# A change to a kernel

A Trainium2 kernel in raw Bass. Each change is traced through the code before it is run; then its result is given, and at the end why.

## The inputs

From the reference program:

~~~python
D_MODEL = 1024
BATCH = 1
SEQ = 1024
DEPTH = 2
POOL_WIDTH = 512
POOL_WINDOWS = (2, 4, 8, 16)
POOL_GROUP = POOL_WIDTH // len(POOL_WINDOWS)
CONV_WIDTH = 512
CONV_K = 3
AB_IN = 2 * POOL_WIDTH + 4 * CONV_WIDTH
AB_MIX = POOL_WIDTH + CONV_WIDTH
MLA_HEADS = 16
QK_NOPE = 64
QK_ROPE = 32
V_HEAD = 64
Q_LORA = 768
KV_LORA = 256
QK_HEAD = QK_NOPE + QK_ROPE
MLA_WIDTH = MLA_HEADS * V_HEAD
C_IN = Q_LORA + KV_LORA + QK_ROPE + MLA_WIDTH
ROPE_THETA = 10000.0
Q_BLOCK = 128
EPS = 1e-6
N_EVEN = (DEPTH + 1) // 2
N_ODD = DEPTH // 2
kernel_name = "hybrid_pool_shortconv_mla_trunk"
_drawn_inputs = setup_inputs
def setup_inputs(seed: int = 0) -> dict:
    key = jax.random.key(seed)
    ks = jax.random.split(key, 17)
    nrm = jax.random.normal
    f32 = jnp.float32
    x = nrm(ks[0], (BATCH, SEQ, D_MODEL), f32)
    offset = jax.random.randint(ks[1], (BATCH, 1), 0, 1024, dtype=jnp.int32)
    positions = (offset + jnp.arange(SEQ, dtype=jnp.int32)[None, :]).astype(jnp.int32)
    return {
        "x": x,
        "positions": positions,
        "norm_ab": 1.0 + 0.02 * nrm(ks[2], (N_EVEN, D_MODEL), f32),
        "w_in_ab": nrm(ks[3], (N_EVEN, D_MODEL, AB_IN), f32) * D_MODEL ** -0.5,
        "pool_w": nrm(ks[4], (N_EVEN, len(POOL_WINDOWS), POOL_GROUP, POOL_GROUP), f32) * POOL_GROUP ** -0.5,
        "pool_scale": 1.0 + 0.1 * nrm(ks[5], (N_EVEN, POOL_WIDTH), f32),
        "conv_w": nrm(ks[6], (N_EVEN, CONV_K, CONV_WIDTH), f32) * CONV_K ** -0.5,
        "w_out_ab": nrm(ks[7], (N_EVEN, AB_MIX, D_MODEL), f32) * AB_MIX ** -0.5,
        "norm_c": 1.0 + 0.02 * nrm(ks[8], (N_ODD, D_MODEL), f32),
        "w_in_c": nrm(ks[9], (N_ODD, D_MODEL, C_IN), f32) * D_MODEL ** -0.5,
        "q_lat_norm": 1.0 + 0.02 * nrm(ks[10], (N_ODD, Q_LORA), f32),
        "w_uq": nrm(ks[11], (N_ODD, Q_LORA, MLA_HEADS * QK_HEAD), f32) * Q_LORA ** -0.5,
        "kv_lat_norm": 1.0 + 0.02 * nrm(ks[12], (N_ODD, KV_LORA), f32),
        "w_ukv": nrm(ks[13], (N_ODD, KV_LORA, MLA_HEADS * (QK_NOPE + V_HEAD)), f32) * KV_LORA ** -0.5,
        "q_head_norm": 1.0 + 0.02 * nrm(ks[14], (N_ODD, QK_HEAD), f32),
        "k_head_norm": 1.0 + 0.02 * nrm(ks[15], (N_ODD, QK_HEAD), f32),
        "w_out_c": nrm(ks[16], (N_ODD, MLA_WIDTH, D_MODEL), f32) * MLA_WIDTH ** -0.5,
    }
def setup_inputs(seed=0):
    import zlib
    import numpy as np
    out = dict(_drawn_inputs(seed))
    spreads = {}
    factors = {'norm_ab': 3.122,
     'norm_c': 8.0,
     'q_lat_norm': 8.0,
     'kv_lat_norm': 8.0,
     'q_head_norm': 8.0,
     'k_head_norm': 8.0}
    for name, (base, spread) in spreads.items():
        noise = np.random.default_rng([zlib.crc32(name.encode()), seed]).standard_normal(out[name].shape)
        drawn = base * np.exp(spread * noise) if base else spread * noise
        out[name] = __import__('jax').numpy.asarray(drawn.astype(out[name].dtype))
    for name, factor in factors.items():
        out[name] = (out[name] * factor).astype(out[name].dtype)
    return out
~~~

## The kernel

This version passes the check below. Parts that the changes do not touch are left out, as marked.

~~~python
from contextlib import ExitStack
import concourse.bass as bass
import numpy as np
from concourse import mybir
F32 = mybir.dt.float32
F32R = mybir.dt.float32r
I32 = mybir.dt.int32
F16 = mybir.dt.float16
ACT = mybir.ActivationFunctionType
ALU = mybir.AluOpType
AX_X = mybir.AxisListType.X
P = 128
BANK = 512
S = 1024
D = 1024
NT = S // P
NK = D // P
WINDOWS = (2, 4, 8, 16)
GROUPS = len(WINDOWS)
MIX = 512
AB_IN = 6 * MIX
CONV_K = 3
HEADS, NOPE, ROPE, VH = 16, 64, 32, 64
QKH = NOPE + ROPE
HALF = ROPE // 2
Q_LORA, KV_LORA = 768, 256
KQ, KKV = Q_LORA // P, KV_LORA // P
# ... lines 28 to 37 left out
BLK = 2 * P
# ... lines 39 to 43 left out
KVG, QG = HPG * (NOPE + VH), HPG * QKH
GROUP_W = KKV * KVG + KQ * QG
def f32(ap):
    return ap.bitcast(F32)
def by_tile(dram):
    return dram.rearrange("(t p) c -> p t c", p=P)
class Chain:
    def __init__(self, eng, sem, base=0):
        self.eng, self.sem, self.base, self.n = eng, sem, base, 0
    def __call__(self, ins):
        self.n += 1
        ins.then_inc(self.sem, 1)
        self.eng.wait_ge(self.sem, self.base + self.n)
# ... lines 57 to 60 left out
        link(nc.vector.tensor_tensor(t, y, y, ALU.mult))
        link(nc.vector.scalar_tensor_tensor(t, t, -0.5, x, ALU.mult, ALU.mult))
        link(nc.vector.scalar_tensor_tensor(y, t, 1.5, y, ALU.add, ALU.mult))
def three_passes(nc, out, w_hi, w_lo, a_hi, a_lo, first, last):
    nc.tensor.matmul(out, w_hi, a_hi, start=first, stop=False)
    nc.tensor.matmul(out, w_hi, a_lo, start=False, stop=False)
    return nc.tensor.matmul(out, w_lo, a_hi, start=False, stop=last)
def phase(nc, name):
    ctx = ExitStack()
    def sb(n, shape, dt=F32):
        return ctx.enter_context(nc.sbuf_tensor(f"{name}_{n}", shape, dt))
    def ps(n, shape):
        return ctx.enter_context(nc.psum_tensor(f"{name}_{n}", shape, F32))
# ... lines 74 to 80 stand in the diff
        w_at = nc.sbuf_base
        w = sb("w", [P, FIRST, NK, P])
        w_lo = nc.alloc_sbuf_tensor_at("mix_w_lo", [P, FIRST, NK, P], F32R, offset=w_at)
        w_hi = sb("w_hi", [P, FIRST, NK, P], F32R)
        pw = sb("pw", [P, GROUPS, P])
        pw_hi = sb("pw_hi", [P, P], F32R)
        pw_lo = sb("pw_lo", [P, P], F32R)
        scl = sb("scl", [P, GROUPS])
        cw = sb("cw", [P, CONV_K, GROUPS])
        u = sb("u", [P, S])
        za = sb("za", [P, S])
        hb = sb("hb", [P, S])
        bb = sb("bb", [P, S])
# ... lines 94 to 97 left out
        d_lo_at = nc.sbuf_base
        d_lo = sb("d_lo", [P, S], F32R)
        ones = nc.alloc_sbuf_tensor_at("mix_ones", [P, P], F32, offset=d_lo_at)
        rstd_all = sb("rstd_all", [P, S])
        count = sb("count", [P, max(WINDOWS)])
        inv = sb("inv", [P, max(WINDOWS)])
        head = sb("head", [P, max(WINDOWS)])
        gam = sb("gam", [P, NK])
        ms = sb("ms", [P, NT])
        rstd = sb("rstd", [P, NT])
        tmp = sb("tmp", [P, NT])
        x_sb = y
# ... lines 110 to 115 stand in the diff
        act_squared, pool_squared, added = sem("act_squared"), sem("pool_squared"), sem("added")
        summed, spread_ready, spread, rstd_set = sem("summed"), sem("spread_ready"), sem("spread"), sem("rstd_set")
        small = [sem(f"small{n}") for n in range(3)]
        hi_done, lo_done, proj_ready, evacuated = sem("hi_done"), sem("lo_done"), sem("proj_ready"), sem("evacuated")
        silued = sem("silued")
        counted, d_ready, pool_ready, mixed = sem("counted"), sem("d_ready"), sem("pool_ready"), sem("mixed")
        chain, pw_high, pw_done = sem("chain"), sem("pw_high"), sem("pw_done")
        N = 6 * GROUPS
# ... lines 124 to 129 stand in the diff
            @block.sync
            def _(sp):
                def load_x(k):
                    sp.dma_start(x_sb[:, k, :], x_t[k * P:(k + 1) * P, :]).then_inc(x_in[k], 16)
                def load(m, j, col):
# ... lines 135 to 141 stand in the diff
                load_x(1)
                first(2)
# ... lines 144 to 155 stand in the diff
                pool.wait_ge(filled, 3)
                nc.gpsimd.affine_select(out=ident[:], in_=ident[:], compare_op=ALU.not_equal, fill=1.0,
                                        base=0, pattern=[[-1, P]], channel_multiplier=1).then_inc(shaped, 1)
                tri = mask[:, S - P:S]
                nc.gpsimd.affine_select(out=tri, in_=tri, compare_op=ALU.is_ge, fill=MASKED,
                                        base=0, pattern=[[-1, P]], channel_multiplier=1)
                nc.gpsimd.iota(count[:], pattern=[[1, max(WINDOWS)]], base=1, channel_multiplier=0,
                               allow_small_or_imprecise_dtypes=True).then_inc(counted, 1)
                for k in range(ACT_SQ, NK):
                    pool.wait_ge(x_in[k], 16)
                    if k >= 6:
                        pool.wait_ge(added, k - 5)
                    nc.gpsimd.tensor_tensor(square_of(k)[:], x_sb[:, k, :], x_sb[:, k, :], ALU.mult).then_inc(pool_squared, 1)
            @block.scalar
            def _(act):
                with nc.allow_non_contiguous_dma(reason="a few scalars per channel"):
# ... lines 172 to 180 stand in the diff
                        act.wait_ge(gamma_in, 16)
                    nc.scalar.activation(act_hi[:, k, :], x_sb[:, k, :], ACT.Copy, scale=gam[:, k:k + 1]).then_inc(x_high, 1)
                def square(k):
                    nc.scalar.activation(square_of(k)[:], x_sb[:, k, :], ACT.Square).then_inc(act_squared, 1)
                for k in range(NK):
                    x_split(k)
                    if k < FIRST:
# ... lines 188 to 193 stand in the diff
                    act.dma_start(cw[:], conv_w.rearrange("k (g p) -> p k g", p=P)).then_inc(small[2], 16)
                act.wait_ge(spread, 1)
                nc.scalar.activation(rstd_all[:], pooled[:], ACT.Copy).then_inc(rstd_set, 1)
                act.wait_ge(small[0], 16)
                for m in range(N):
                    if m % 6 == 0:
                        if m:
# ... lines 201 to 208 stand in the diff
            @block.vector
            def _(dve):
                nc.vector.memset(ident[:], 0.0).then_inc(filled, 1)
                nc.vector.memset(mask[:], 0.0).then_inc(filled, 1)
# ... lines 213 to 219 stand in the diff
                    nc.vector.scalar_tensor_tensor(act_lo[:, k, :], x_sb[:, k, :], gam[:, k:k + 1], f32(act_hi[:, k, :]),
                                                   ALU.mult, ALU.subtract).then_inc(x_done, 1)
                def add_square(k):
                    total = sums[:, 0]
                    if k < ACT_SQ:
                        dve.wait_ge(act_squared, k + 1)
                    else:
                        dve.wait_ge(pool_squared, k - ACT_SQ + 1)
                    if k > 1:
                        dve.wait_ge(added, k - 1)
                    nc.vector.tensor_tensor(total, square_of(0)[:] if k == 1 else total, square_of(k)[:],
                                            ALU.add).then_inc(added, 1)
                dve.wait_ge(gamma_in, 16)
                for k in range(NK):
                    x_low(k)
                    if k < FIRST:
                        low(k)
# ... lines 237 to 242 stand in the diff
                diagonal = sums[:, 1].rearrange("p (t c) -> p t c", t=NT)
                dve.wait_ge(shaped, 1)
                nc.vector.tensor_tensor(diagonal, ident[:].unsqueeze(1).to_broadcast([P, NT, P]),
                                        rstd[:].unsqueeze(2).to_broadcast([P, NT, P]), ALU.mult).then_inc(spread_ready, 1)
                dve.wait_ge(counted, 1)
                dve.wait_ge(small[1], 16)
                dve.wait_ge(small[2], 16)
                dve.wait_ge(rstd_set, 1)
                def pool_sums(g, m):
                    win = WINDOWS[g]
                    src, n = u, 0
                    step = 1
                    while step < win:
                        dst = sums[:, n % 2]
# ... lines 257 to 263 stand in the diff
                    other = sums[:, n % 2]
                    link(nc.vector.scalar_tensor_tensor(other[:, win:], src[:, win:], 1.0 / win, u[:, win:],
                                                        ALU.mult, ALU.subtract))
                    link(nc.vector.tensor_tensor(other[:, :win], head[:, :win], u[:, :win], ALU.subtract))
                    link(nc.vector.tensor_copy(d_hi[:], other))
                    nc.vector.tensor_tensor(d_lo[:], other, f32(d_hi[:]), ALU.subtract).then_inc(d_ready, 1)
                def conv(g):
                    ch, acc = sums[:, 0], sums[:, 1]
                    dve.wait_ge(d_ready, g + 1)
                    link(nc.vector.tensor_tensor(ch, cb[:], hb[:], ALU.mult))
                    link(nc.vector.tensor_scalar(acc, ch, cw[:, 2, g:g + 1], None, ALU.mult))
                    for k in (1, 0):
                        lag = CONV_K - 1 - k
                        link(nc.vector.scalar_tensor_tensor(acc[:, lag:], ch[:, :S - lag], cw[:, k, g:g + 1],
# ... lines 278 to 284 stand in the diff
                    nc.vector.tensor_tensor(dest[m % 6][:], proj[:, m % FIRST], rstd_all[:], ALU.mult).then_inc(evacuated, 1)
                    if m % 6 == 1:
                        dve.wait_ge(evacuated, m + 1)
                        dve.wait_ge(pw_high, g + 1)
                        nc.vector.tensor_tensor(pw_lo[:], pw[:, g], f32(pw_hi[:]), ALU.subtract).then_inc(pw_done, 1)
                        pool_sums(g, m + 2)
                    if m % 6 == 4:
                        dve.wait_ge(evacuated, m + 1)
                        conv(g)
                        dve.wait_ge(pool_ready, g + 1)
                        dve.wait_ge(silued, 2 * g + 1)
                        nc.vector.scalar_tensor_tensor(y[:, g, :], pooled[:], scl[:, g:g + 1], za[:],
                                                       ALU.mult, ALU.mult).then_inc(mixed, 1)
                    if m % 6 == 5:
                        dve.wait_ge(silued, 2 * g + 2)
# ... lines 300 to 308 stand in the diff
                        m = 6 * g + j
                        pe.wait_ge(lo_done, m + 1)
# ... lines 311 to 317 stand in the diff
                def pool_map(g):
                    pe.wait_ge(pw_done, g + 1)
                    pe.wait_ge(d_ready, g + 1)
                    if not isinstance(g, int):
                        pe.wait_ge(mixed, g)
                    for c in range(2):
                        cols = slice(c * BANK, (c + 1) * BANK)
                        last = three_passes(nc, pooled[:, cols], pw_hi[:], pw_lo[:],
                                            d_hi[:, cols], d_lo[:, cols], True, True)
                    last.then_inc(pool_ready, 1)
                def token_sums():
                    pe.wait_ge(added, NK - 1)
                    for t in range(NT):
                        last = nc.tensor.matmul(pooled[:, t:t + 1], sums[:, 0, t * P:(t + 1) * P], ones[:, 0:1],
                                                start=True, stop=True)
                    last.then_inc(summed, 1)
                def spread_rstd():
                    pe.wait_ge(spread_ready, 1)
                    for c in range(2):
                        cols = slice(c * BANK, (c + 1) * BANK)
                        last = nc.tensor.matmul(pooled[:, cols], ones[:], sums[:, 1, cols], start=True, stop=True)
                    last.then_inc(spread, 1)
                for k in range(NK):
                    pe.wait_ge(x_done, k + 1)
                    for j in range(FIRST):
                        if k == 0:
                            pe.wait_ge(lo_done, j + 1)
                        for c in range(2):
                            last = project(j, k, c)
                        if k == NK - 1:
                            last.then_inc(proj_ready, 1)
# ... lines 349 to 352 left out
                project_group(0, FIRST)
                with pe.Fori(1, GROUPS) as g:
                    project_group(g, 0)
class Weights:
    def __init__(self, nc, keep, name):
        self.nc = nc
        self.w = keep.enter_context(nc.sbuf_tensor(f"{name}_w", [P, 2, NK, P], F32))
        self.w_hi = keep.enter_context(nc.sbuf_tensor(f"{name}_w_hi", [P, 2, NK, P], F32R))
        self.w_lo = keep.enter_context(nc.sbuf_tensor(f"{name}_w_lo", [P, 2, NK, P], F32R))
        self.w_loaded = [keep.enter_context(nc.semaphore(f"{name}_w_loaded{n}")) for n in range(2)]
        self.hi_done = keep.enter_context(nc.semaphore(f"{name}_hi_done"))
        self.lo_done = keep.enter_context(nc.semaphore(f"{name}_lo_done"))
    def load(self, sp, w_in, m, slot, col):
        sp.wait_ge(self.lo_done, m + 1)
        sp.dma_start(self.w[:, slot], w_in.rearrange("(k p) n -> p k n", p=P)[:, :, col]).then_inc(
            self.w_loaded[slot], 16)
    def high(self, act, m, proj_ready=None):
        act.wait_ge(self.w_loaded[m % 2], 16 * (m // 2 + 1))
        if proj_ready is not None:
            act.wait_ge(proj_ready, m + 1)
        self.nc.scalar.activation(self.w_hi[:, m % 2], self.w[:, m % 2], ACT.Copy).then_inc(self.hi_done, 1)
    def low(self, dve, m):
        dve.wait_ge(self.hi_done, m + 1)
        self.nc.vector.tensor_tensor(self.w_lo[:, m % 2], self.w[:, m % 2], f32(self.w_hi[:, m % 2]),
                                     ALU.subtract).then_inc(self.lo_done, 1)
def output_projection(nc, name, features, res_dram, dest, w, w_hi, w_lo, w_in, norm=None, following=None):
    ctx, sb, ps, sem = phase(nc, name)
    with ctx:
# ... lines 381 to 389 left out
        if norm:
            gamma, ident, act_hi, act_lo = norm
            gam = sb("gamma", [P, D])
# ... lines 393 to 402 left out
        with nc.Block() as block:
            @block.sync
            def _(sp):
                def load(t):
                    n = t % SLOTS
                    sp.dma_start(res[:, n, :], res_dram[t * P:(t + 1) * P, :]).then_inc(res_in[n], 16)
                for t in range(SLOTS):
                    load(t)
                if following:
                    for m in range(2):
                        following[1].load(sp, following[0], m, m, slice(m * P, (m + 1) * P))
                for t in range(NT):
# ... lines 415 to 417 left out
                    if t and t - 1 + SLOTS < NT:
# ... lines 419 to 422 left out
                        load(before + SLOTS)
# ... lines 424 to 426 left out
            def _(act):
                if norm:
                    act.dma_start(gam[:], gamma.to_broadcast([P, D])).then_inc(gamma_in, 16)
                def split_features(t, ks=slice(0, NK)):
                    if t >= 2:
                        act.wait_ge(projected, t - 1)
                    nc.scalar.activation(a_hi[:, t % 2, ks], features[:, ks, t * P:(t + 1) * P],
                                         ACT.Copy).then_inc(a_high, 1)
                split_features(0, slice(0, NK // 2))
                for k in range(NK):
                    if k == 1:
                        split_features(0, slice(NK // 2, NK))
                    act.wait_ge(w_in, 16 * NK)
                    nc.scalar.activation(w_hi[:, k, :], w[:, k, :], ACT.Copy).then_inc(w_high, 1)
                split_features(1)
                for t in range(NT):
# ... lines 443 to 450 left out
                    if norm:
                        act.wait_ge(turned, t + 1)
                        nc.scalar.activation(act_hi[:, :, t * P:(t + 1) * P], tp[:], ACT.Copy).then_inc(act_high, 1)
                    if following and t in (2, 3):
                        following[1].high(act, t - 2)
            @block.vector
            def _(dve):
# ... lines 458 to 460 left out
                def low_features(t, half=1):
                    ks = slice(0, NK) if t else slice(half * NK // 2, (half + 1) * NK // 2)
                    dve.wait_ge(a_high, t + half + 1)
                    nc.vector.tensor_tensor(a_lo[:, t % 2, ks], features[:, ks, t * P:(t + 1) * P],
                                            f32(a_hi[:, t % 2, ks]), ALU.subtract).then_inc(a_done, 1)
                low_features(0, 0)
                for k in range(NK):
# ... lines 468 to 470 left out
                    nc.vector.tensor_tensor(w_lo[:, k, :], w[:, k, :], f32(w_hi[:, k, :]),
# ... lines 472 to 476 left out
                for t in range(NT):
# ... lines 478 to 481 left out
                    if norm:
                        one = slice(t, t + 1)
# ... lines 484 to 490 left out
                    if norm:
                        dve.wait_ge(act_high, t + 1)
                        cols = slice(t * P, (t + 1) * P)
                        nc.vector.tensor_tensor(act_lo[:, :, cols], tp[:], f32(act_hi[:, :, cols]),
                                                ALU.subtract).then_inc(act_done, 1)
                    if following and t in (2, 3):
                        following[1].low(dve, t - 2)
            @block.tensor
            def _(pe):
                def transpose(t):
# ... lines 501 to 503 left out
                    for k in range(NK):
                        last = nc.tensor.transpose(tp[:, k], xn[:, k * P:(k + 1) * P], ident[:])
                    last.then_inc(turned, 1)
                for t in range(NT):
                    pe.wait_ge(a_done, t + 2 if t else 1)
                    pe.wait_ge(added, t + 1)
                    for k in range(NK):
# ... lines 511 to 516 left out
                        for c in range(2):
                            cols = slice(c * BANK, (c + 1) * BANK)
                            last = three_passes(nc, out[:, t % 2, cols], a_hi[:, t % 2, k], a_lo[:, t % 2, k],
                                                w_hi[:, k, cols], w_lo[:, k, cols], k == 0, k == NK - 1)
                    last.then_inc(projected, 1)
                if following:
                    early, ps_next = following[1], following[2]
                    pe.wait_ge(act_done, NT // 2)
                    for m in range(2):
                        pe.wait_ge(early.lo_done, m + 3)
                        pe.wait_ge(added, NT + 1 + m)
                        for k in range(NK):
                            if m and k == 3:
                                transpose(NT - 1)
                            three_passes(nc, ps_next[:, m, :BANK], early.w_hi[:, m, k], early.w_lo[:, m, k],
                                         act_hi[:, k, :BANK], act_lo[:, k, :BANK], k == 0, k == NK - 1)
def latent_projection(nc, w_in, positions, q_lat_g, kv_lat_g, q_head_g, k_head_g, ident, act_hi, act_lo,
                      latent, gate, rms_qkv, q_tab, k_rope, k_rope_ss, gain, score_scale, rms_v, v_unscale, weights,
                      proj, w_ukv, w_uq, w_next, w_next_in):
    ctx, sb, ps, sem = phase(nc, "lat")
    with ctx:
        w_hi, w_lo, lo_done = weights.w_hi, weights.w_lo, weights.lo_done
# ... lines 539 to 569 left out
        proj_ready, evacuated = sem("proj_ready"), sem("evacuated")
# ... lines 571 to 575 left out
        LAT = KQ + KKV
        N = LAT + 1 + NK
        TOP_AT, SPREAD_AT = 2 * NT + P, 2 * NT + 2 * P
        with nc.Block() as block:
            @block.sync
            def _(sp):
                with sp.Fori(1, LAT // 2) as i:
                    for e in range(2):
                        weights.load(sp, w_in, 2 * i + e, e, bass.ds(sp.snap(i * 2 * P + e * P), P))
                for k in range(KKV):
                    sp.dma_start(w_next[0][:, k, :], w_ukv[k * P:(k + 1) * P, :KVG]).then_inc(w_next_in, 16)
                for k in range(KQ):
                    sp.dma_start(w_next[1][:, k, :], w_uq[k * P:(k + 1) * P, :QG]).then_inc(w_next_in, 16)
                weights.load(sp, w_in, LAT, 0, slice(LAT * P, LAT * P + P))
                with sp.Fori(0, NK // 2) as i:
                    for e in range(2):
                        weights.load(sp, w_in, 2 * i + LAT + 1 + e, 1 - e, bass.ds(sp.snap(i * 2 * P + Z_COL + e * P), P))
# ... lines 593 to 606 left out
            def _(act):
# ... lines 608 to 616 left out
                for m in range(N):
                    if 1 <= m < N - 1:
                        weights.high(act, m + 1, proj_ready)
                    act.wait_ge(proj_ready, m + 3)
                    src = proj[:, m % 2]
# ... lines 622 to 627 left out
                    if m < LAT:
                        nc.scalar.activation(latent[:, m, :], src, ACT.Copy, scale=gam[:, m:m + 1])
# ... lines 630 to 642 left out
                    elif m == LAT:
                        nc.scalar.activation(krt[0:ROPE, :], src[0:ROPE, :], ACT.Copy).then_inc(evacuated, 1)
# ... lines 645 to 647 left out
            def _(dve):
# ... lines 649 to 656 left out
                for which, quarter in ((0, 0.0), (1, 0.25)):
                    r = red[:, which]
# ... lines 659 to 663 left out
                    if which:
# ... lines 665 to 667 left out
                    weights.low(dve, 2 + which)
# ... lines 669 to 680 left out
                for which, tab in ((0, q_tab), (1, ktab)):
                    g1, g2 = head_g[:, which, NOPE:NOPE + HALF], head_g[:, which, NOPE + HALF:]
                    for n, (g, f) in enumerate(((g1, cos), (g2, sin), (g1, sin), (g2, cos))):
                        link(nc.vector.tensor_tensor(tab[:, n], f, by_token(g), ALU.mult))
                for m in range(4, LAT + 6):
                    weights.low(dve, m)
# ... lines 687 to 705 left out
                for m in range(LAT + 6, N):
                    weights.low(dve, m)
# ... lines 708 to 717 left out
                nc.vector.tensor_tensor(top_diag[0:VGROUPS, :], ident[0:VGROUPS, 0:VGROUPS],
# ... lines 719 to 726 left out
            def _(pe):
                def tile(m, slot, chunks=range(2)):
                    pe.wait_ge(lo_done, m + 3)
                    pe.wait_ge(evacuated, m + 1)
                    for c in chunks:
                        for k in range(NK):
                            cols = slice(c * BANK, (c + 1) * BANK)
                            last = three_passes(nc, proj[:, slot, cols], w_hi[:, slot, k], w_lo[:, slot, k],
                                                act_hi[:, k, cols], act_lo[:, k, cols], k == 0, k == NK - 1)
                    last.then_inc(proj_ready, 1)
                pe.sem_inc(proj_ready, 2)
# ... lines 738 to 751 left out
                for t in range(NT):
                    last = nc.tensor.transpose(turned_ps[:, t], krt[0:ROPE, t * P:(t + 1) * P],
                                               ident[0:ROPE, 0:ROPE])
                last.then_inc(small_ready, 1)
# ... lines 756 to 758 left out
                tile(N - 2, 1)
                pe.wait_ge(peaked, 1)
                nc.tensor.transpose(small_ps[0:VGROUPS, TOP_AT - P:TOP_AT], w_top[:], ident[:]).then_inc(peak_turned, 1)
                tile(N - 1, 0)
# ... lines 763 to 777 left out
def heads_and_attention(nc, w_ukv, w_uq, w_raw, w_place, w_in, latent, lat_lo, rms_qkv, rms_v, q_tab, k_rope, k_rope_ss,
                        gain, qk_d, v_d, score_scale, v_unscale, ident, mask, gate, w_out, w_next, w_next_in):
    ctx, sb, ps, sem = phase(nc, "heads")
    with ctx:
# ... lines 782 to 785 left out
        AHEAD, BEHIND, TURN_LAG, PIECES = 2, 2, 5, 6
# ... lines 787 to 814 left out
        def at(name, shape, dt, offset):
            return nc.alloc_sbuf_tensor_at(f"heads_{name}", shape, dt, offset=offset)
        half = KKV * KVG * 4
        kv_hi = [at("kv_hi0", [P, KKV, KVG], F32R, w_hi_at), kv_hi1]
        uq_hi = [at("uq_hi0", [P, KQ, QG], F32R, w_hi_at + half), uq_hi1]
        kv_raw, uq_raw = [w_raw[0], kv_raw1], [w_raw[1], uq_raw1]
        kv_lo = [at("kv_lo0", [P, KKV, KVG], F32R, w_place), at("kv_lo1", [P, KKV, KVG], F32R, kv_at1)]
        uq_lo = [at("uq_lo0", [P, KQ, QG], F32R, w_place + half), at("uq_lo1", [P, KQ, QG], F32R, uq_at1)]
        HALF_T = 2 * S * 2
        k_t = [at("k_t0", [P, 2, S], F16, w_hi_at), at("k_t1", [P, 2, S], F16, w_hi_at + 2 * HALF_T)]
        q_t = [at("q_t0", [P, 2, S], F16, w_hi_at + HALF_T), at("q_t1", [P, 2, S], F16, w_place)]
        v_st = at("v_st", [P, NT, 2 * VH], F32, w_place + HALF_T)
        probs_small = at("probs_small", [P, 2, BANK], F32, w_place + HALF_T + NT * 2 * VH * 4)
        pt_hi = at("pt_hi", [P, PIECES, BANK], F16, lat_hi_at)
        pt_lo = at("pt_lo", [P, PIECES, BANK], F16, lat_hi_at + PIECES * BANK * 2)
        o_at = lat_hi_at + PIECES * BANK * 4
        o_raw = at("o_raw", [P, 2, 4, 2 * VH], F32, o_at)
        o_sum = at("o_sum", [P, 2, 4, VH], F32, o_at + 16 * VH * 4)
        o_pair = at("o_pair", [P, 2, NT, 2 * VH], F32, o_at + 24 * VH * 4)
        probs_big = [probs_big0, at("probs_big1", [P, S], F32, o_at + 56 * VH * 4)]
# ... lines 835 to 869 left out
        def weight(tiles_kv, tiles_uq, g, chunk):
            name, k = chunk
            return (tiles_kv if name == "kv" else tiles_uq)[g % 2][:, k, :]
# ... lines 873 to 880 left out
        def roots(u, which):
            b, j = divmod(u, QUAD)
            return rs[:, b % 2, j, which].unsqueeze(2)
# ... lines 884 to 893 left out
        N = HEADS * NT
# ... lines 895 to 905 left out
        for n in range(N + BEHIND + TURN_LAG + 1):
            if n < N:
# ... lines 908 to 922 left out
        def scores(i, lo, hi):
            return (s_big if i >= 4 else s_small)[:, lo:hi]
        def probs(n, lo, hi):
            big = tile_of(n)[1] >= 4
            return probs_big[n // 2 % 2][:, lo:hi] if big else probs_small[:, n // 2 % 2, lo:hi]
# ... lines 928 to 935 left out
        with nc.Block() as block:
            @block.sync
            def _(sp):
# ... lines 939 to 960 left out
                def load_qk(h):
                    e, first = h % 2, slice(h * BLK, (h + 1) * BLK)
                    sp.dma_start_transpose(k_t[e][:], qk_d[:, 1, first]).then_inc(qk_in[e], 16)
                    sp.dma_start_transpose(q_t[e][:], qk_d[:, 0, first]).then_inc(qk_in[e], 16)
# ... lines 965 to 987 left out
                for k in range(NK):
                    sp.dma_start(w_next[:, k, :], w_out[k * P:(k + 1) * P, :]).then_inc(w_next_in, 16)
# ... lines 990 to 1000 left out
            def _(act):
                def weight_high(g, chunk):
                    if g:
                        act.wait_ge(w_landed, 16 * NCH * g)
                    else:
                        act.wait_ge(w_in, 16 * NCH)
                    nc.scalar.activation(weight(kv_hi, uq_hi, g, chunk), weight(kv_raw, uq_raw, g, chunk),
                                         ACT.Copy).then_inc(w_high, 1)
                def kv_split(c):
                    nc.scalar.activation(kv_features(lat_hi, c), kv_features(latent, c), ACT.Copy).then_inc(akv_high, 1)
                def q_split(t):
                    nc.scalar.activation(q_features(lat_hi, t), q_features(latent, t), ACT.Copy).then_inc(aq_high, 1)
                def head_split(w):
# ... lines 1014 to 1018 left out
                    nc.scalar.activation(y[:, w % 2, :, :, :QKH], x[:, w % XSLOTS], ACT.Copy).then_inc(y_high, 1)
# ... lines 1020 to 1025 left out
                def high(n, k):
                    width = len(pieces(tile_of(n)[1])[k]) * P
                    q = piece_no(n, k)
                    act.wait_ge(pt_ready, q + 1)
                    if q >= PIECES:
                        act.wait_ge(pv_done, q - PIECES + 1)
                    nc.scalar.activation(pt_hi[:, q % PIECES, :width], t_ps[:, banks[("piece", n, k)] % 3, :width],
                                         ACT.Copy).then_inc(pt_high, 1)
                def copy_out(g):
# ... lines 1035 to 1037 left out
                    nc.scalar.activation(o_raw[:, g % 2], o_ps[:, g % 2], ACT.Copy,
# ... lines 1039 to 1045 left out
                for u in range(UNITS):
# ... lines 1047 to 1054 left out
                    nc.scalar.activation(v[:, u % VSLOTS], kv_view(u)[:, :, NOPE:], ACT.Copy,
# ... lines 1056 to 1058 left out
                    nc.scalar.activation(x[:, u % XSLOTS, 1, :, :NOPE], kv_view(u)[:, :, :NOPE], ACT.Copy, scale=rms_kv)
# ... lines 1060 to 1068 left out
                    nc.scalar.activation(x[:, u % XSLOTS, 0], q_view(u), ACT.Copy, scale=rms_q)
# ... lines 1070 to 1075 left out
                for n in range(N + BEHIND):
                    if n < N:
                        for k in range(len(pieces(tile_of(n)[1]))):
                            high(n, k)
                    if n + AHEAD < N:
# ... lines 1081 to 1087 left out
            def _(dve):
                link = Chain(dve, chain)
                def weight_low(g, chunk):
                    dve.wait_ge(w_high, NCH * g + chunks.index(chunk) + 1)
                    nc.vector.tensor_tensor(weight(kv_lo, uq_lo, g, chunk), weight(kv_raw, uq_raw, g, chunk),
                                            f32(weight(kv_hi, uq_hi, g, chunk)), ALU.subtract).then_inc(w_done, 1)
# ... lines 1094 to 1119 left out
                def maxima(n):
# ... lines 1121 to 1125 left out
                    nc.vector.tensor_tensor_reduce(probs(n, 0, width), scores(i, 0, width), mask[:, S - width:],
                                                   score_scale[:], 3e38, ALU.add, ALU.min,
                                                   neg_max[:, h % 2, i:i + 1]).then_inc(s_free, 1)
                def low(n, k):
                    width = len(pieces(tile_of(n)[1])[k]) * P
                    q = piece_no(n, k)
                    dve.wait_ge(pt_high, q + 1)
                    nc.vector.tensor_tensor(pt_lo[:, q % PIECES, :width], t_ps[:, banks[("piece", n, k)] % 3, :width],
                                            pt_hi[:, q % PIECES, :width], ALU.subtract).then_inc(pt_low, 1)
# ... lines 1135 to 1177 left out
                for n in range(N + BEHIND + TURN_LAG + 1):
                    if n + AHEAD < N:
                        maxima(n + AHEAD)
                    if n < N:
                        for k in range(len(pieces(tile_of(n)[1]))):
                            low(n, k)
# ... lines 1184 to 1258 left out
            def _(pe):
                def score_tile(n):
# ... lines 1261 to 1266 left out
                    qs = slice(i * P, (i + 1) * P)
                    for kc in range(i // 4 + 1):
                        ks = slice(kc * BANK, min((kc + 1) * BANK, (i + 1) * P))
                        last = three_passes(nc, scores(i, ks.start, ks.stop), q_t[e][0:QKH, 0, qs],
                                            q_t[e][0:QKH, 1, qs], k_t[e][0:QKH, 0, ks], k_t[e][0:QKH, 1, ks],
                                            True, True)
                    last.then_inc(s_ready, 1)
                def transposes(n, k):
# ... lines 1275 to 1280 left out
                    for r, j in enumerate(pieces(tile_of(n)[1])[k]):
                        last = nc.tensor.transpose(t_ps[:, b, r * P:(r + 1) * P], probs(n, j * P, (j + 1) * P), ident[:])
                    last.then_inc(pt_ready, 1)
                def product(n, k):
# ... lines 1285 to 1296 left out
                    for r, j in enumerate(pieces(i)[k]):
                        blk = slice(r * P, (r + 1) * P)
                        nc.tensor.matmul(out, pt_hi[:, q % PIECES, blk], v2[e][:, j, :], start=(j == 0), stop=False)
                        last = nc.tensor.matmul(out[:, :VH], pt_lo[:, q % PIECES, blk], v2[e][:, j, :VH],
                                                start=False, stop=(j == i))
                    last.then_inc(pv_done, 1)
                def turn(pair, c):
                    b = bank_free(pe, ("turn", pair, c))
                    pe.wait_ge(o_scaled, 4 * pair + 4)
                    for r in range(4):
                        last = nc.tensor.transpose(t_ps[:, b, r * P:(r + 1) * P], o_pair[:, pair % 2, 4 * c + r, :], ident[:])
                    last.then_inc(o_turned, 1)
                for u in range(UNITS):
                    g, t = divmod(u, NT)
                    tokens = slice(t * P, (t + 1) * P)
# ... lines 1312 to 1318 left out
                    for k in range(KKV):
                        if t == 0:
                            pe.wait_ge(w_done, NCH * g + k + 1)
                        last = three_passes(nc, kv_ps[:, u % 2], lat_hi[:, KQ + k, tokens], lat_lo[:, KQ + k, tokens],
                                            kv_hi[g % 2][:, k, :], kv_lo[g % 2][:, k, :], k == 0, k == KKV - 1)
                    last.then_inc(kv_ready, 1)
# ... lines 1325 to 1328 left out
                    for k in range(KQ):
                        if t == 0:
                            pe.wait_ge(w_done, NCH * g + KKV + k + 1)
                        last = three_passes(nc, q_ps[:, u % 2, :QG], lat_hi[:, k, tokens], lat_lo[:, k, tokens],
                                            uq_hi[g % 2][:, k, :], uq_lo[g % 2][:, k, :], k == 0, k == KQ - 1)
                    last.then_inc(q_ready, 1)
                for n in range(N + BEHIND + TURN_LAG + 1):
                    if n + AHEAD < N:
                        score_tile(n + AHEAD)
                    old = n - BEHIND
                    new_pieces = len(pieces(tile_of(n)[1])) if n < N else 0
                    old_pieces = len(pieces(tile_of(old)[1])) if 0 <= old < N else 0
# ... lines 1341 to 1349 left out
def hybrid_trunk(nc, x, x_t, positions, norm_ab, w_in_ab, pool_w, pool_scale, conv_w, w_out_ab, norm_c, w_in_c,
# ... lines 1351 to 1354 left out
    with ExitStack() as keep:
        def sb(n, shape, dt=F32, ctx=keep):
            return ctx.enter_context(nc.sbuf_tensor(n, shape, dt))
        ident = sb("ident", [P, P])
        mask = sb("mask", [P, S])
# ... lines 1360 to 1366 left out
        q_tab = sb("q_tab", [P, 4, NT, HALF])
        BIG = NK * S * 4
        base = -(-nc.sbuf_base // 32) * 32
        sb("arena01", [P, 2, NK, S])
        w_out0_in = keep.enter_context(nc.semaphore("w_out0_in"))
        w_out1_in = keep.enter_context(nc.semaphore("w_out1_in"))
        def big(n, name, dt=F32):
            return nc.alloc_sbuf_tensor_at(name, [P, NK, S], dt, offset=base + n * BIG)
        w_kv_in = keep.enter_context(nc.semaphore("w_kv_in"))
        with ExitStack() as layers:
            sb("arena23", [P, 2, NK, S], F32, layers)
            w_out0, w_out0_lo = big(0, "w_out0"), big(0, "w_out0_lo", F32R)
# ... lines 1379 to 1385 stand in the diff
                              w_out0_in, (norm_c, ident, act1_hi, act1_lo), (w_in_c[0], lat_weights, lat_ps))
            latent, gate = big(1, "latent"), big(0, "gate")
            w_place = -(-nc.sbuf_base // 32) * 32
            sb("w_place", [P, w_place - nc.sbuf_base + GROUP_W * 4], mybir.dt.uint8, layers)
            w_raw = (nc.alloc_sbuf_tensor_at("kv_raw0", [P, KKV, KVG], F32, offset=w_place),
                     nc.alloc_sbuf_tensor_at("uq_raw0", [P, KQ, QG], F32, offset=w_place + KKV * KVG * 4))
            latent_projection(nc, w_in_c[0], positions[0], q_lat_norm[0], kv_lat_norm[0], q_head_norm,
                              k_head_norm, ident, act1_hi, act1_lo, latent, gate, rms_qkv, q_tab, k_rope,
                              k_rope_ss, gain, score_scale, rms_v, v_unscale, lat_weights, lat_ps, w_ukv[0], w_uq[0], w_raw, w_kv_in)
        w_out1 = big(1, "w_out1")
        heads_and_attention(nc, w_ukv[0], w_uq[0], w_raw, w_place, w_kv_in, latent, big(1, "lat_lo", F32R), rms_qkv,
                            rms_v, q_tab, k_rope, k_rope_ss, gain, qk_d, v_d, score_scale, v_unscale, ident, mask,
                            gate, w_out_c[0], w_out1, w_out1_in)
        with nc.sbuf_tensor("w_out1_hi", [P, NK, D], F32R) as w_hi:
            output_projection(nc, "out1", gate, x1_d, out[0], w_out1, w_hi, big(1, "w_out1_lo", F32R), w_out1_in)
INPUTS = ["x", "x_t", "positions", "norm_ab", "w_in_ab", "pool_w", "pool_scale", "conv_w", "w_out_ab", "norm_c",
          "w_in_c", "q_lat_norm", "w_uq", "kv_lat_norm", "w_ukv", "q_head_norm", "k_head_norm", "w_out_c"]
def kernel(**inputs):
# ... lines 1404 to 1407 left out
    for name in INPUTS:
        a = np.ascontiguousarray(inputs["x"][0].T if name == "x_t" else inputs[name])
# ... lines 1410 to 1415 left out
~~~

## The check

Each version is built for the chip and then run in the instruction-level simulator with its race detector on. The run must end, and the outputs must be finite and agree with the reference within bounds. A version can fail by a data race, a semaphore race, a deadlock, NaN or inf, wrong values, a read of memory that it has not written, or a refusal by the build. The simulator fills memory that was never written with NaN and refuses most reads of bytes that still belong to an earlier tile.

## Change 1, to the kernel above

~~~diff
--- before.py
+++ after.py
@@ -74,7 +74,8 @@
     def sem(n):
         return ctx.enter_context(nc.semaphore(f"{name}_{n}"))
     return ctx, sb, ps, sem
-def mixers(nc, x_t, gamma, w_in, pool_w, pool_scale, conv_w, ident, mask, act_hi, act_lo, y, w_out, w_next, w_next_in):
+def mixers(nc, x_t, gamma, w_in, pool_w, pool_scale, conv_w, ident, mask, act_hi, act_lo, y, w_out, w_next, w_next_in,
+           early_w, early_hi, early_lo):
     ctx, sb, ps, sem = phase(nc, "mix")
     with ctx:
         FIRST = 3
@@ -110,6 +111,7 @@
         proj = ps("proj", [P, FIRST, S])
         pooled = ps("pooled", [P, S])
         w_loaded = [sem(f"w_loaded{n}") for n in range(FIRST)]
+        early_loaded = [sem(f"early_loaded{n}") for n in range(FIRST)]
         filled, shaped, gamma_in = sem("filled"), sem("shaped"), sem("gamma_in")
         x_in = [sem(f"x_in{k}") for k in range(NK)]
         x_high, x_done = sem("x_high"), sem("x_done")
@@ -124,6 +126,10 @@
         dest = [u, za, hb, bb, cb, zb]
         w_rows = w_in.rearrange("(k p) n -> p k n", p=P)
         ACT_SQ = NK // 2
+        def weight(m, which):
+            early = 3 <= m < 6
+            tile = ((early_w, early_hi, early_lo) if early else (w, w_hi, w_lo))[which]
+            return tile[:, m % FIRST]
         def square_of(k):
             return dest[k % 6]
         with nc.Block() as block:
@@ -135,7 +141,8 @@
                     sp.wait_ge(proj_ready, m + 1)
                     sp.dma_start(w[:, j % FIRST], w_rows[:, :, col]).then_inc(w_loaded[j % FIRST], 16)
                 def first(j):
-                    sp.dma_start(w[:, j], w_rows[:, :, j * MIX:j * MIX + P]).then_inc(w_loaded[j], 16)
+                    sp.dma_start(weight(j, 0), w_rows[:, :, j * MIX:j * MIX + P]).then_inc(
+                        w_loaded[j] if j < FIRST else early_loaded[j - FIRST], 16)
                 load_x(0)
                 first(0)
                 first(1)
@@ -144,12 +151,12 @@
                 for k in range(2, NK):
                     load_x(k)
                 for j in range(FIRST, 6):
-                    load(j, j, slice(j * MIX, j * MIX + P))
-                for k in range(NK):
-                    sp.dma_start(w_next[:, k, :], w_out[k * P:(k + 1) * P, :]).then_inc(w_next_in, 16)
+                    first(j)
                 with sp.Fori(1, GROUPS) as g:
                     for j in range(6):
                         load(6 * g + j, j, bass.ds(sp.snap(g * P + j * MIX), P))
+                for k in range(NK):
+                    sp.dma_start(w_next[:, k, :], w_out[k * P:(k + 1) * P, :]).then_inc(w_next_in, 16)
             @block.gpsimd
             def _(pool):
                 nc.gpsimd.memset(ones[:], 1.0).then_inc(filled, 1)
@@ -172,9 +179,14 @@
                     act.dma_start(gam[:], gamma.rearrange("(k p) -> p k", p=P)).then_inc(gamma_in, 16)
                 act.sem_inc(proj_ready, FIRST)
                 def high(m):
-                    act.wait_ge(w_loaded[m % FIRST], 16 * (m // FIRST + 1))
-                    act.wait_ge(proj_ready, m + 1)
-                    nc.scalar.activation(w_hi[:, m % FIRST], w[:, m % FIRST], ACT.Copy).then_inc(hi_done, 1)
+                    if m < FIRST:
+                        act.wait_ge(w_loaded[m], 16)
+                    elif m < 6:
+                        act.wait_ge(early_loaded[m - FIRST], 16)
+                    else:
+                        act.wait_ge(w_loaded[m % FIRST], 16 * (m // FIRST))
+                        act.wait_ge(proj_ready, m + 1)
+                    nc.scalar.activation(weight(m, 1), weight(m, 0), ACT.Copy).then_inc(hi_done, 1)
                 def x_split(k):
                     act.wait_ge(x_in[k], 16)
                     if k == 0:
@@ -188,6 +200,7 @@
                         high(k)
                     if 1 <= k <= ACT_SQ:
                         square(k - 1)
+                high(FIRST)
                 act.dma_start(pw[:], pool_w.rearrange("g c d -> c g d")).then_inc(small[0], 16)
                 with nc.allow_non_contiguous_dma(reason="a few scalars per channel"):
                     act.dma_start(scl[:], pool_scale.rearrange("(g p) -> p g", p=P)).then_inc(small[1], 16)
@@ -201,8 +214,8 @@
                             act.wait_ge(pw_done, m // 6)
                             act.wait_ge(pool_ready, m // 6)
                         nc.scalar.activation(pw_hi[:], pw[:, m // 6], ACT.Copy).then_inc(pw_high, 1)
-                    if FIRST - 1 <= m < N - 1:
-                        high(m + 1)
+                    if FIRST - 1 <= m < N - 2:
+                        high(m + 2)
                     if m % 6 in (1, 5):
                         act.wait_ge(evacuated, m + 1)
                         nc.scalar.activation(dest[m % 6][:], dest[m % 6][:], ACT.Silu).then_inc(silued, 1)
@@ -213,7 +226,7 @@
                 link = Chain(dve, chain)
                 def low(m):
                     dve.wait_ge(hi_done, m + 1)
-                    nc.vector.tensor_tensor(w_lo[:, m % FIRST], w[:, m % FIRST], f32(w_hi[:, m % FIRST]),
+                    nc.vector.tensor_tensor(weight(m, 2), weight(m, 0), f32(weight(m, 1)),
                                             ALU.subtract).then_inc(lo_done, 1)
                 def x_low(k):
                     dve.wait_ge(x_high, k + 1)
@@ -237,6 +250,7 @@
                     if k >= 2:
                         add_square(k - 1)
                 add_square(NK - 1)
+                low(FIRST)
                 dve.wait_ge(summed, 1)
                 link(nc.vector.tensor_scalar(ms[:], pooled[:, :NT], 1.0 / D, EPS, ALU.mult, ALU.add))
                 rsqrt(nc, link, rstd[:], tmp[:], ms[:])
@@ -257,7 +271,8 @@
                         link(nc.vector.tensor_tensor(dst[:, step:], src[:, step:], src[:, :S - step], ALU.add))
                         link(nc.vector.tensor_copy(dst[:, :step], src[:, :step]))
                         src, n, step = dst, n + 1, 2 * step
-                    low(m)
+                    if g:
+                        low(m)
                     link(nc.vector.tensor_scalar(head[:, :win], count[:, :win], float(win), None, ALU.min))
                     link(nc.vector.reciprocal(inv[:, :win], head[:, :win]))
                     link(nc.vector.tensor_tensor(head[:, :win], src[:, :win], inv[:, :win], ALU.mult))
@@ -278,7 +293,7 @@
                                                             acc[:, lag:], ALU.mult, ALU.add))
                     link(nc.vector.tensor_tensor(acc, acc, bb[:], ALU.mult))
                 for m in range(N):
-                    if FIRST - 1 <= m < N - 1 and m % 6 != 2:
+                    if FIRST <= m < N - 1 and m % 6 != 2:
                         low(m + 1)
                     g = m // 6
                     dve.wait_ge(proj_ready, m + FIRST + 1)
@@ -300,9 +315,9 @@
                         nc.vector.tensor_tensor(y[:, GROUPS + g, :], sums[:, 1], zb[:], ALU.mult)
             @block.tensor
             def _(pe):
-                def project(slot, k, c):
+                def project(m, k, c):
                     cols = slice(c * BANK, (c + 1) * BANK)
-                    return three_passes(nc, proj[:, slot, cols], w_hi[:, slot, k], w_lo[:, slot, k],
+                    return three_passes(nc, proj[:, m % FIRST, cols], weight(m, 1)[:, k], weight(m, 2)[:, k],
                                         act_hi[:, k, cols], act_lo[:, k, cols], k == 0, k == NK - 1)
                 def project_group(g, j0):
                     for j in range(j0, 6):
@@ -311,7 +326,7 @@
                         pe.wait_ge(evacuated, m - FIRST + 1)
                         for c in range(2):
                             for k in range(NK):
-                                last = project(j % FIRST, k, c)
+                                last = project(j if isinstance(g, int) else 6 + j, k, c)
                         last.then_inc(proj_ready, 1)
                         if j == 4:
                             pool_map(g)
@@ -1379,7 +1394,9 @@
             features, act1_lo = big(2, "features"), big(2, "act1_lo", F32R)
             act1_hi = big(3, "act1_hi", F32R)
             mixers(nc, x_t, norm_ab[0], w_in_ab[0], pool_w[0], pool_scale[0], conv_w[0], ident, mask,
-                   big(1, "act0_hi", F32R), big(3, "act0_lo", F32R), features, w_out_ab[0], w_out0, w_out0_in)
+                   big(1, "act0_hi", F32R), big(3, "act0_lo", F32R), features, w_out_ab[0], w_out0, w_out0_in,
+                   *(nc.alloc_sbuf_tensor_at(f"early_{n}", [P, 3, NK, P], dt, offset=base + at * 3 * NK * P * 4)
+                     for n, dt, at in (("w", F32, 0), ("hi", F32R, 1), ("lo", F32R, 0))))
             lat_weights = Weights(nc, layers, "lat")
             lat_ps = layers.enter_context(nc.psum_tensor("lat_proj", [P, 2, S], F32))
             output_projection(nc, "out0", features, x[0], x1_d, w_out0, big(1, "w_out0_hi", F32R), w_out0_lo,
~~~

### Trace

1. Hunks in order.
   - `mixers` gains `early_w, early_hi, early_lo`.
   - Three semaphores `early_loaded[0..2]` are added.
   - `weight(m, which)` picks the early tiles for m = 3..5, else `w, w_hi, w_lo`, at slot m % 3.
   - SP: `first(j)` now serves j = 0..5. The waits on `proj_ready` for m = 3..5 go. The `w_next` loads move behind the Fori.
   - ACT: `high` has three cases and new `w_loaded` thresholds. `high(FIRST)` is added after the k loop. The lookahead becomes `high(m + 2)` for 2 <= m < 22.
   - DVE: `low` uses `weight`. `low(FIRST)` is added after `add_square(NK - 1)`. `pool_sums` calls `low(m)` only for g > 0. The lower bound of the low loop becomes 3.
   - PE: `project` takes m in place of a slot. The group call passes `j` or `6 + j`.
   - Caller: three tensors are placed inside the arena.

2. Placement. One tile is 3 * 8 * 128 * 4 = 12,288 bytes per partition. `early_w` and `early_lo` sit at base + 0..12,288, and `early_hi` at base + 12,288..24,576. BIG is 8 * 1024 * 4 = 32,768, so all stay inside big(0). `act0_hi` is big(1), `features` (also `x_sb`) is big(2), and `act0_lo` is big(3). The only printed sharer is `w_out0` with its low half. No allocated space is added, and three semaphores are small beside the 256 on the core that the Trainium skill's overview gives, of which some are reserved.

3. Who writes the early tiles before their reads? `first(3)` has j = 3, so the DMA goes to `early_w[:, 0]` and adds 16 to `early_loaded[0]`. j = 4 and 5 fill slots 1 and 2. `high(3)` does `act.wait_ge(early_loaded[m - FIRST], 16)`, then writes `early_hi[:, 0]`. `low(3)` waits for `hi_done` 4 and writes `early_lo[:, 0]` over the raw bytes. PE waits for `lo_done` 4. Each name has its writer and wait, and 16 is the full DMA count.

4. Is the aliasing of `early_lo` on `early_w` sound? The subtraction reads and writes the same element addresses with 4-byte types, at shift zero. ACT's read of the raw bytes completed before `hi_done` reached m + 1. Both operands are in SBUF, and the halves are declared F32R as the matmul's operands were. `weight(m, 1)[:, k]` indexes an access pattern of shape [128, 8, 128] down to [128, 128], as `dst[:, step:]` elsewhere indexes one. This closes.

5. `w_loaded` counts. Slot 0 gets m = 0, 6, 9, ..., 21, so totals are 16, 32, 48, ..., 112. `high(6)` waits for 16 * (6 // 3) = 32, `high(9)` for 48 and `high(21)` for 16 * 7 = 112. Slot 2 gets 2, 8, ..., 23: `high(23)` waits for 16 * 7 = 112, its seventh load. Can a later DMA meet an earlier wait? Load 9 waits for `proj_ready` 10, which means 3 + 7, so projection 6 is complete. That in turn needed `high(6)`. Only one load per slot is outstanding.

6. Reuse of `w` and `w_hi`. Load 6 waits for `proj_ready` 7, so projections 0..3 are complete. The last user of slot 0 was projection 0. Load 7 waits for 8, and its slot's last user was projection 1. At m = 9 the previous user is 6, and the wait for 10 covers exactly projection 6. ACT's overwrite of `w_hi` carries the same `proj_ready` m + 1, and DVE's old read of that slot lies before `lo_done`, which PE had awaited. For m = 3..5 the removed wait guarded nothing, because those bytes are first used there.

7. The moved `w_next` loads overwrite all of big(0), early tiles included. Could PE still read `early_hi[:, 2]`? The last Fori trip, g = 3 and j = 5, has m = 23 and waits for `proj_ready` 24 = 3 + 21. Projection 20 is complete, and the Trainium skill's TensorE page says matmuls start and complete in program order, so projections 3..5 are complete. ACT's and DVE's uses precede those through `hi_done` and `lo_done`. The `output_projection` copy waits for `16 * NK`, so a late load is still awaited before use.

8. `hi_done` order. ACT issues 0, 1, 2 in the k loop, then 3. At m = 2 comes 4, at m = 3 comes 5, at m = 4 comes 6, and at m = 21 comes 23. That is 24 increments in index order. `lo_done` order: 0, 1, 2, then `low(3)`. m = 2 issues none, m = 3 gives 4, m = 5 gives 6, m = 7 gives 8, and then `pool_sums(1, 9)` gives 9. m = 8 skips, m = 9 gives 10, and m = 22 gives 23. Each index appears once, and skipping in `pool_sums(0, 3)` matches the added `low(3)`.

9. Can the deeper ACT lookahead deadlock? At iteration m, `high(m + 2)` needs projection m - 1.
   - m = 2: `high(4)` needs only its DMA.
   - m = 4: `high(6)` needs projection 3, whose needs are `lo_done` 4 and `evacuated` 1. Both are available.
   - m = 5: `high(7)` needs projection 4, which PE issues before `pool_map(0)`.
   - m = 6: ACT waits for `pw_done` 1 and `pool_ready` 1, then `high(8)` needs projection 5, after `pool_map(0)`. That map needs `d_ready` 1 from DVE iteration 1. Projection 5 needs `lo_done` 6 from DVE iteration 4 and `evacuated` 3. DVE iteration 4 needs `high(5)`, issued at ACT iteration 3.
   - m = 7: `high(9)` needs projection 6, with `lo_done` 7 from DVE iteration 5 and `evacuated` 4. DVE iteration 5 waits for `silued` 2 only after its evacuation, and ACT delivered it at its iteration 5. `pool_sums(1, 9)` then finds `high(9)` ahead of ACT's wait for `evacuated` 8.
   - m = 21: `high(23)` needs projection 20, with `lo_done` 21 from DVE iteration 19.
   No cycle appears. Later groups repeat g = 1.

10. Startup. `high(3)` stands before the `pw`, `scl` and `cw` DMAs, but waits only for SP's `first(3)`, which has no semaphore wait. `low(3)` stands before `wait_ge(summed, 1)`, and PE's sums depend on `added`, issued earlier on DVE. No circular wait follows.

11. PE indices. With Python g = 0, j = 3..5 gives early tiles and `proj` slots 0..2. In the Fori, g is no int, so 6 + j = 6..11 selects `w_hi` and `w_lo` at slots 0..2, equal to j % 3, and the loads use `w[:, j % FIRST]`. The startup loop uses m = 0..2. PSUM banks, start flags and waits on `evacuated` are unchanged, so the accumulation groups stay as they were.

12. Weighing. The riskiest new access is the `w_out0` load over the early tiles. It is closed by the last `sp.wait_ge(proj_ready, m + 1)` at 24. Counts, aliases and wait order agree throughout, and lines 349 to 352 were not needed. The forecast is that the version passes.

Verdict before the run: it passes the check (chance of passing: 93 in 100).

### Result

The version passed the check. It also gave the right result on a Trainium2 chip.

## Why change 1 passed

A near version failed with a semaphore race:

~~~text
SemaphoreRace: Activation (I-172) waits for semaphore $103 mix_w_loaded0 >= 16, which can be met by SP (I-65) (incremented it to 16) and also by SP (I-75) (incremented it to 32): on hardware the wait may pass after either.
~~~

From that version to this one:

~~~diff
--- before.py
+++ after.py
@@ -112,4 +112,5 @@
         pooled = ps("pooled", [P, S])
         w_loaded = [sem(f"w_loaded{n}") for n in range(FIRST)]
+        early_loaded = [sem(f"early_loaded{n}") for n in range(FIRST)]
         filled, shaped, gamma_in = sem("filled"), sem("shaped"), sem("gamma_in")
         x_in = [sem(f"x_in{k}") for k in range(NK)]
@@ -141,5 +142,6 @@
                     sp.dma_start(w[:, j % FIRST], w_rows[:, :, col]).then_inc(w_loaded[j % FIRST], 16)
                 def first(j):
-                    sp.dma_start(weight(j, 0), w_rows[:, :, j * MIX:j * MIX + P]).then_inc(w_loaded[j % FIRST], 16)
+                    sp.dma_start(weight(j, 0), w_rows[:, :, j * MIX:j * MIX + P]).then_inc(
+                        w_loaded[j] if j < FIRST else early_loaded[j - FIRST], 16)
                 load_x(0)
                 first(0)
@@ -178,6 +180,10 @@
                 act.sem_inc(proj_ready, FIRST)
                 def high(m):
-                    act.wait_ge(w_loaded[m % FIRST], 16 * (m // FIRST + 1))
-                    if m >= 6:
+                    if m < FIRST:
+                        act.wait_ge(w_loaded[m], 16)
+                    elif m < 6:
+                        act.wait_ge(early_loaded[m - FIRST], 16)
+                    else:
+                        act.wait_ge(w_loaded[m % FIRST], 16 * (m // FIRST))
                         act.wait_ge(proj_ready, m + 1)
                     nc.scalar.activation(weight(m, 1), weight(m, 0), ACT.Copy).then_inc(hi_done, 1)
~~~

The change lets SP load the weights of m = 3..5 with no wait, because `weight(m, which)` sends them to early tiles. The bytes were then safe, but the counts were the easy place to break. In the near version `first(j)` ended in `.then_inc(w_loaded[j % FIRST], 16)`, so the loads of m = 0 and m = 3 both raised `mix_w_loaded0` with no wait on SP between them. The message says just that: ACT's wait for `>= 16` can be met by SP I-65 (to 16) or I-75 (to 32). Likely these are `first(0)` and `first(3)`, and the wait is `high(0)`'s. The rule comes from the message; the Trainium skill's DMA page gives the chip's side: two DMAs in flight on one semaphore can fill a count before either has fully landed.

Here `w_loaded[j] if j < FIRST else early_loaded[j - FIRST]` gives each early load its own semaphore, and `high` waits on it for 16. The Fori loads keep `w_loaded`, with threshold `16 * (m // FIRST)`: 32 for m = 6. Load 6 comes after `sp.wait_ge(proj_ready, m + 1)`, which is 7, so projection 3 is complete, and PE reached it only after `high(0)` had passed its wait.

The moved `w_next` loads over the early tiles follow `proj_ready` 24, when projection 20 is complete.

The trace in hindsight. The forecast was right. Step 5 decided it, with step 3: it counts `w_loaded` as 16, 32, ..., 112 and asks whether a later DMA can meet an earlier wait. It tests that on load 9 against `high(6)` and not on load 6 against `high(0)`, the pair nearest the near version's fault. The fact behind its "Only one load per slot is outstanding" covers that pair: load 6 waits for `proj_ready` 7. The trace does not say that sharing `w_loaded` for m = 3..5 would have raced.

Recounted: 12,288 bytes a tile, 32,768 for `BIG`, 24 = 3 + 21, and one increment of `lo_done` per index all stand. One sentence is false: step 2 calls `w_out0` with its low half the only printed sharer of big(0), but the caller also places `gate` there with `big(0, "gate")`. It does no harm, because `gate` is used only from `latent_projection` on, after `mixers` and the first output projection. The pass settles the doubts about aliasing `early_lo` on `early_w` and about deadlock in the deeper lookahead.

To carry over. When a wait before a DMA is removed because its data moves to a fresh buffer, check whether its completion semaphore is shared with an earlier DMA whose wait may still be pending, and recount every later threshold on that semaphore.
